# A change to a kernel

A Trainium2 kernel in Tile for eight cores. Each change is traced through the code before it is run; then its result is given, and at the end why.

## The inputs

From the reference program:

~~~python
D_MODEL = 1024
BATCH = 1
SEQ = 1024
DEPTH = 2
N_MIX = 2
N_RWKV = (DEPTH + 1) // 2
N_ATTN = DEPTH // 2
N_VRES = max(N_RWKV - 1, 0)
RWKV_HEAD = 64
RWKV_HEADS = D_MODEL // RWKV_HEAD
DECAY_LORA = 64
ICLR_LORA = 64
VRES_LORA = 32
GATE_LORA = 128
GN_EPS = 64e-5
HEAD_DIM = 64
N_Q_HEADS = D_MODEL // HEAD_DIM
N_KV_HEADS = 4
GROUP = N_Q_HEADS // N_KV_HEADS
QKV_DIM = (N_Q_HEADS + 2 * N_KV_HEADS) * HEAD_DIM
WINDOW = 128
BLOCK = 128
ROPE_THETA = 500000.0
ROPE_DIM = HEAD_DIM // 4
D_FF = ((8 * D_MODEL // 3 + 255) // 256) * 256
RMS_EPS = 1e-6
kernel_name = "hybrid_rwkv7_swa_sink_swiglu_sandwich"
_drawn_inputs = setup_float32
def setup_float32(seed: int = 0) -> dict:
    key = jax.random.key(0)
    ks = iter(jax.random.split(key, 40))
    D, H, N = D_MODEL, RWKV_HEADS, RWKV_HEAD
    nrm = lambda shape, scale: scale * jax.random.normal(next(ks), shape, jnp.float32)
    return {
        "x": nrm((BATCH, SEQ, D), 1.0),
        "norm_g": 1.0 + nrm((DEPTH, 4, D), 0.05),
        "rwkv_x_mix": jax.random.uniform(next(ks), (N_RWKV, 6, D), jnp.float32),
        "rwkv_w_rkv": nrm((N_RWKV, 3, D, D), D ** -0.5),
        "rwkv_w0": jax.random.uniform(next(ks), (N_RWKV, D), jnp.float32, -6.5, -1.5),
        "rwkv_w1": nrm((N_RWKV, D, DECAY_LORA), D ** -0.5),
        "rwkv_w2": nrm((N_RWKV, DECAY_LORA, D), 0.1 * DECAY_LORA ** -0.5),
        "rwkv_a0": nrm((N_RWKV, D), 0.1),
        "rwkv_a1": nrm((N_RWKV, D, ICLR_LORA), D ** -0.5),
        "rwkv_a2": nrm((N_RWKV, ICLR_LORA, D), 0.5 * ICLR_LORA ** -0.5),
        "rwkv_v0": 1.0 + nrm((N_VRES, D), 0.1),
        "rwkv_v1": nrm((N_VRES, D, VRES_LORA), D ** -0.5),
        "rwkv_v2": nrm((N_VRES, VRES_LORA, D), 0.5 * VRES_LORA ** -0.5),
        "rwkv_g1": nrm((N_RWKV, D, GATE_LORA), D ** -0.5),
        "rwkv_g2": nrm((N_RWKV, GATE_LORA, D), GATE_LORA ** -0.5),
        "rwkv_k_k": 0.85 + nrm((N_RWKV, D), 0.05),
        "rwkv_k_a": 1.0 + nrm((N_RWKV, D), 0.05),
        "rwkv_r_k": -0.04 + nrm((N_RWKV, H, N), 0.05),
        "rwkv_lnx_w": 1.0 + nrm((N_RWKV, D), 0.05),
        "rwkv_lnx_b": nrm((N_RWKV, D), 0.02),
        "rwkv_w_o": nrm((N_RWKV, D, D), D ** -0.5),
        "attn_w_qkv": nrm((N_ATTN, D, QKV_DIM), D ** -0.5),
        "attn_b_qkv": nrm((N_ATTN, QKV_DIM), 0.02),
        "attn_sinks": nrm((N_ATTN, N_Q_HEADS), 1.0),
        "attn_w_o": nrm((N_ATTN, N_Q_HEADS * HEAD_DIM, D), (N_Q_HEADS * HEAD_DIM) ** -0.5),
        "attn_b_o": nrm((N_ATTN, D), 0.02),
        "ffn_w_gate_up": nrm((DEPTH, D, 2 * D_FF), D ** -0.5),
        "ffn_w_down": nrm((DEPTH, D_FF, D), D_FF ** -0.5),
    }
def setup_float32(seed=0):
    import zlib
    import numpy as np
    out = dict(_drawn_inputs(seed))
    spreads = {}
    factors = {'rwkv_w1': 8.0, 'rwkv_w2': 8.0, 'attn_sinks': 6.84}
    for name, (base, spread) in spreads.items():
        noise = np.random.default_rng([zlib.crc32(name.encode()), seed]).standard_normal(out[name].shape)
        drawn = base * np.exp(spread * noise) if base else spread * noise
        out[name] = __import__('jax').numpy.asarray(drawn.astype(out[name].dtype))
    for name, factor in factors.items():
        out[name] = (out[name] * factor).astype(out[name].dtype)
    return out
def setup_inputs():
    return {k: jnp.asarray(v).astype(jnp.bfloat16) for k, v in setup_float32(0).items()}
~~~

## The kernel

This version passes the check below. Parts that the changes do not touch are left out, as marked.

~~~python
import numpy as np
import ml_dtypes
import concourse.bass as bass
import concourse.tile as tile
from concourse import mybir
from concourse.kernels.custom_comms.mesh import tile_mesh_allgather_device, tile_mesh_alltoall_device
BF = mybir.dt.bfloat16
F32 = mybir.dt.float32
ACT = mybir.ActivationFunctionType
ALU = mybir.AluOpType
AX = mybir.AxisListType
GROUPS = [list(range(8))]
C8 = ("core_a", "core_b", "hbm")
P = 128
D = 1024
FF = 2816
REXP = 56
NWA = 5
NWC = 3
REF = REXP * float(np.log(2.0))
C0 = -0.5 * float(np.exp(-0.5))
def input_shard_spec():
# ... lines 23 to 49 left out
    hs = np.zeros((128, 2), np.float32)
# ... lines 51 to 53 left out
    return np.concatenate(cols, axis=1).astype(ml_dtypes.bfloat16)
def _rope():
    pos = np.arange(1024, dtype=np.float32)
    inv = (np.float32(500000.0) ** (-np.arange(0, 16, 2, dtype=np.float32) / np.float32(16.0))).astype(np.float32)
    ang = (pos[:, None] * inv[None, :]).astype(np.float32)
    return np.concatenate([np.cos(ang), np.sin(ang)], axis=1).astype(np.float32)
def _amask():
    q = np.arange(128)[:, None]
    kj = np.arange(256)[None, :]
    rel = q + 128 - kj
    band = (rel >= 0) & (rel < 128)
    out = np.zeros((8, 128, 256), np.float32)
    for c in range(8):
        ok = band & ((c > 0) | (kj >= 128))
        out[c] = np.where(ok, 0.0, -1e30)
    return out.astype(ml_dtypes.bfloat16)
def kernel(tc, ins, outs):
    nc = tc.nc
    V, S, G, T, SY = nc.vector, nc.scalar, nc.gpsimd, nc.tensor, nc.sync
    def act(out, in_, func=ACT.Copy, **kw):
        return S.activation(out, in_, func, **kw)
    cst_d = nc.inline_tensor(_consts(), "cst_tab")
    rope_d = nc.inline_tensor(_rope(), "rope_tab")
# ... lines 77 to 80 left out
    pid = SY.partition_id()
    pidv = V.partition_id()
    x = ins["x"]
    import contextlib
    es = contextlib.ExitStack()
    with es:
        cp = es.enter_context(tc.sbuf_pool(name="cp", bufs=1))
# ... lines 88 to 92 left out
        def pbank(dt=F32):
            return ps1.tile([P, 512 if dt == F32 else 1024], dt, name="pj", tag="pj")
        bk = {"p": psA}
        def cbank(dt=F32):
            return bk["p"].tile([P, 512 if dt == F32 else 1024], dt, name="cj", tag="cj")
        NCST = 128 * 12 + 512 + 2
        cst = cp.tile([P, NCST], BF, name="cst")
        IDN = cst[:, 0:128]
        NDG = cst[:, 128:256]
        GM = cst[:, 256:768]
        M8 = cst[:, 768:896]
        LV = {b: cst[:, 896 + 128 * i: 1024 + 128 * i] for i, b in enumerate((8, 16, 32, 64))}
        BON = cst[:, 1408:1536]
        SCM = cst[:, 1536:2048]
        HS = cst[:, 2048:2050]
        wk_cm = tc.sbuf_pool(name="wk", bufs=1)
        wk = wk_cm.__enter__()
        wa2 = wk.tile([P, 128], BF, name="wa2")
        g2 = wk.tile([P, 128], BF, name="g2")
        prf = wk.tile([P, 12], F32, name="prf")
        Sbd = [wk.tile([P, 128], BF, name=f"Sbd{c}") for c in range(8)]
        Abd = [wk.tile([P, 128], BF, name=f"Abd{c}") for c in range(8)]
        ysend = wk.tile([P, 8, 128], BF, name="ysend")
        outs_h = []
        for hf in range(2):
            outs_h.append(dict(
                v=wk.tile([P, 512], BF, name=f"v{hf}"), bt=wk.tile([P, 512], BF, name=f"bt{hf}"),
                kt=wk.tile([P, 512], BF, name=f"kt{hf}"), ar=wk.tile([P, 4, 2, 128], BF, name=f"ar{hf}"),
                gt=wk.tile([P, 512], BF, name=f"gt{hf}"), bv=wk.tile([P, 512], BF, name=f"bv{hf}"),
                eC=wk.tile([P, 4], F32, name=f"eC{hf}"), pC=wk.tile([P, 4], F32, name=f"pC{hf}")))
        pre_cm = tc.sbuf_pool(name="pre", bufs=1, side="right")
        pre = pre_cm.__enter__()
        hT = [pre.tile([P, 8, 516], BF, name=f"hT{h}") for h in range(2)]
        W1 = pre.tile([P, 8, 384], BF, name="W1")
        W2 = pre.tile([P, 8, 384], BF, name="W2")
        lor = pre.tile([P, 8, 256], BF, name="lor")
# ... lines 129 to 132 left out
        xo = cp.tile([P, D], BF, name="xo")
        xpr = xp.tile([1, D], BF, name="xpr")
        raws = [None] * 6
        def ldraw(j):
            w_ = 64 if j in (3, 4) else 128
            r_ = xp.tile([P, 8, w_], BF, name=f"raw{j}")
            src = ins["rwkv_w_rkv"][0, j] if j < 3 else ins[{3: "rwkv_w1", 4: "rwkv_a1", 5: "rwkv_g1"}[j]][0]
            SY.dma_start(out=r_[:], in_=src.rearrange("(p k) n -> p k n", k=8))
            raws[j] = r_
        SY.dma_start(out=xo[:], in_=x[0, bass.ds(pid * 128, 128), :])
        SY.dma_start(out=xpr[:], in_=x[0, bass.ds((pid * 128 + 1023) % 1024, 1), :])
        pmk = xp.tile([1, 1], F32, name="pmk")
        SY.dma_start(out=pmk[:], in_=pm_d[bass.ds(pid * 128, 1), :])
        mixt = xp.tile([P, 6, 8], BF, name="mixt")
        S.dma_start(out=mixt[:], in_=ins["rwkv_x_mix"][0].rearrange("j (p k) -> p j k", k=8))
        gnt = xp.tile([P, 8], BF, name="gnt")
        S.dma_start(out=gnt[:], in_=ins["norm_g"][0, 0, :].rearrange("(p k) -> p k", k=8))
        S.dma_start(out=cst[:, 0:128], in_=cst_d[:, 0:128])
        for j in (1, 0, 2, 3, 4, 5):
            ldraw(j)
        prm = xp.tile([P, 7], BF, name="prm")
        for i, n in enumerate(["rwkv_w0", "rwkv_a0", "rwkv_k_k", "rwkv_k_a", "rwkv_lnx_w", "rwkv_lnx_b"]):
            SY.dma_start(out=prm[:, i:i + 1], in_=ins[n].rearrange("o p -> p o"))
        SY.dma_start(out=prm[:, 6:7], in_=ins["rwkv_r_k"][0].flatten().rearrange("(p o) -> p o", o=1))
        SY.dma_start(out=wa2[0:64, :], in_=ins["rwkv_w2"][0])
        SY.dma_start(out=wa2[64:128, :], in_=ins["rwkv_a2"][0])
        SY.dma_start(out=g2[:], in_=ins["rwkv_g2"][0])
        SY.dma_start(out=cst[:, 128:NCST], in_=cst_d[:, 128:NCST])
        gate = {"ap": None}
        def slot(pool):
            w = pool.tile([P, 8, D], BF, name="w", tag="w")
            if gate["ap"] is not None:
                G.tensor_copy(w[0:1, 0, 0:1], gate["ap"])
                G.tensor_copy(w[0:1, 0, 512:513], gate["ap"])
            return w
        def ld_rows(pool, src, r0, nt):
            w = slot(pool)
            SY.dma_start(out=w[:, 0:nt, :], in_=src[r0:r0 + nt * 128, :].rearrange("(k p) n -> p k n", p=P))
            return w
        def ld_gu(pool, l, n):
            w = slot(pool)
            wd = 512 if n < 5 else 256
            src = ins["ffn_w_gate_up"][l].rearrange("(k p) n -> p k n", k=8)
            SY.dma_start(out=w[:, :, 0:wd], in_=src[:, :, n * 512:n * 512 + wd])
            SY.dma_start(out=w[:, :, 512:512 + wd], in_=src[:, :, FF + n * 512:FF + n * 512 + wd])
            return w
        def ld_qkv(pool, c0, cn):
            w = slot(pool)
            src = ins["attn_w_qkv"][0].rearrange("(k p) n -> p k n", k=8)
            SY.dma_start(out=w[:, :, 0:cn], in_=src[:, :, c0:c0 + cn])
            return w
# ... lines 184 to 191 left out
        state = {"next": 0}
        def prefetch(pool):
            if state["next"] < len(jobs):
                queue.append((jobs[state["next"]](pool), pool))
                state["next"] += 1
        freed = []
        def take():
            w, pool = queue.pop(0)
            freed.append(pool)
            return w
        def refill():
            while freed:
                prefetch(freed.pop(0))
        rb = cp.tile([P, 2], F32, name="rb")
        V.memset(rb[:, 0:1], REF)
        V.memset(rb[:, 1:2], -REF)
        nh = cp.tile([P, 16], F32, name="nh")
        G.memset(nh[:], -0.5)
        ph5 = cp.tile([P, 1], F32, name="ph5")
        G.memset(ph5[:], 0.5)
        mg = xp.tile([P, 2, 6, 8], F32, name="mg")
# ... lines 213 to 215 left out
        scr = xp.tile([P, D], BF, name="scr")
        scr2 = xp.tile([1, D], BF, name="scr2")
        ssx = xp.tile([P, 2], F32, name="ssx")
        rsx = xp.tile([P, 2], F32, name="rsx")
        WL = xp.tile([P, 2, 8, 256], BF, name="WL")
        V.memset(ssx[:], 0.0)
        hb = xp.tile([P, D], BF, name="hb")
        hs_ = [xp.tile([P, 516], BF, name=f"hs{i}") for i in range(2)]
        def scl(dst, src, j, v, on_act, ks=range(8)):
            for k in ks:
                sc_ = mg[:, v, j, k:k + 1]
                if on_act:
                    act(dst(k), src[:, k, :], ACT.Copy, scale=sc_)
                else:
                    V.tensor_scalar(dst(k), src[:, k, :], sc_, None, ALU.mult)
        def sclw(j, v, ks=range(8)):
            W_ = (W1, W2)[v]
            scl(lambda k: W_[:, k, j * 128:(j + 1) * 128], raws[j], j, v, (j, v) in ((1, 1), (2, 1)), ks)
# ... lines 234 to 272 left out
        mine = xp.tile([P, 256], BF, name="mine")
# ... lines 274 to 280 left out
        thg = xp.tile([P, 128], BF, name="thg")
# ... lines 282 to 292 left out
        bonr = wk.tile([P, 128], BF, name="bonr")
        V.tensor_scalar(bonr[:], BON, rkp, None, ALU.mult)
        ng8 = xp.tile([8, D], BF, name="ng8")
        SY.dma_start(out=ng8[:], in_=ins["norm_g"].rearrange("l n d -> (l n) d"))
        gT = cp.tile([P, 8, 8], F32, name="gT")
# ... lines 298 to 304 left out
        sf0 = wk.tile([P, 64], F32, name="sf0")
        V.memset(sf0[:], 0.0)
        sb0 = wk.tile([P, 64], BF, name="sb0")
# ... lines 308 to 310 left out
        def h1(shape, dt, name, bufs=1):
            return hp.tile(shape, dt, name=name, bufs=bufs)
        def proj(hf, m):
            pp = pbank()
            for k in range(8):
                o = (k % 4) * 129
                hh = hT[k // 4][:, 4 * hf:4 * hf + 4, :]
                T.matmul(pp[:], W1[:, k, m * 128:(m + 1) * 128], hh[:, :, o + 1:o + 129], start=(k == 0), stop=False)
                T.matmul(pp[:], W2[:, k, m * 128:(m + 1) * 128], hh[:, :, o:o + 128], start=False, stop=(k == 7))
            return pp
        H = [dict(), dict()]
        def projk(hf):
            pk = proj(hf, 1)
            kkr = h1([P, 512], BF, "kkr", 2)
            act(kkr[:], pk[:], ACT.Copy, scale=kkp)
            k0 = h1([P, 512], BF, "k0", 2)
            V.tensor_copy(k0[:], pk[:])
            ksq = h1([P, 512], BF, "ksq", 2)
            G.tensor_tensor(ksq[:], kkr[:], kkr[:], ALU.mult)
            H[hf].update(kkr=kkr, k0=k0, ksq=ksq)
        def projr(hf):
            pr = proj(hf, 0)
            r_ = h1([P, 512], BF, "r_", 2)
            act(r_[:], pr[:])
            H[hf]["r"] = r_
        def projv(hf):
            pv = proj(hf, 2)
            act(outs_h[hf]["v"][:], pv[:])
        def kss(hf):
            pss = pbank()
            for j in range(4):
                T.matmul(pss[:, 2 * j:2 * j + 2], H[hf]["ksq"][:, j * 128:(j + 1) * 128], HS, start=True, stop=True)
            rk8 = h1([P, 8], F32, "rk8")
            V.tensor_scalar(rk8[:], pss[:, 0:8], 1e-24, None, ALU.max)
            G.tensor_tensor(rk8[:], rk8[:], nh[:, 0:8], ALU.pow)
            rkb = h1([P, 8, 64], BF, "rkb")
            V.tensor_copy(rkb[:], rk8[:].unsqueeze(2).to_broadcast([P, 8, 64]))
            H[hf]["rkb"] = rkb
# ... lines 349 to 362 left out
        def kkn_(hf):
            rkb = H[hf]["rkb"]
            prs = pbank()
            for j in range(4):
                T.matmul(prs[:, j * 128:(j + 1) * 128], rkb[:, 2 * j:2 * j + 2, :].rearrange("p a b -> p (a b)"), IDN, start=True, stop=True)
            kkn = h1([P, 512], BF, "kkn")
            V.tensor_tensor(kkn[:], H[hf]["kkr"][:], prs[:], ALU.mult)
            H[hf]["kkn"] = kkn
        def elem(hf):
            A = outs_h[hf]
# ... lines 373 to 399 left out
        def bonus(hf):
            A = outs_h[hf]
            rkk = h1([P, 512], BF, "ksq", 2)
            G.tensor_tensor(rkk[:], H[hf]["r"][:], H[hf]["k"][:], ALU.mult)
            pb = pbank()
            T.matmul(pb[:], bonr[:], rkk[:], start=True, stop=True)
            V.tensor_tensor(A["bv"][:], A["v"][:], pb[:], ALU.mult)
            pg = pbank()
            T.matmul(pg[:], g2[:], lor[:, 4 * hf:4 * hf + 4, 128:256], start=True, stop=True)
            act(A["gt"][:], pg[:])
        idb = IDN.unsqueeze(1).to_broadcast([P, 2, 128])
        def bc2(m):
            return m.unsqueeze(1).to_broadcast([P, 2, 128])
        def flat(t_):
            n = len(t_.shape)
            return t_[:].rearrange("p a b -> p (a b)" if n == 3 else "p a b c -> p (a b c)")
        C = [dict() for _ in range(8)]
        SL = [slice(j % 4 * 128, j % 4 * 128 + 128) for j in range(8)]
        def O(j, n):
            return outs_h[j // 4][n]
        def solve(js, ck):
            def h5():
                return ck.tile([P, 2, 128], BF, name="h5", bufs=12)
            def t4():
                return ck.tile([P, 2, 2, 128], BF, name="tt", bufs=8)
            for j in js:
                g = ck.tile([P, 2, 4, 128], BF, name="g")
# ... lines 427 to 438 left out
                gi = ck.tile([P, 2, 128], BF, name="gi")
# ... lines 440 to 470 left out
            for j in js:
                dg = ck.tile([P, 128], BF, name="dg", bufs=2)
# ... lines 473 to 478 left out
                tk = ck.tile([P, 3, 128], BF, name="tk")
                nc.any.tensor_copy(flat(tk), tp[:, 0:384])
                yr = ck.tile([P, 2, 128], BF, name="yr")
# ... lines 482 to 523 left out
            for j in js:
# ... lines 525 to 528 left out
                wu = ck.tile([P, 2, 2, 64], BF, name="wu")
                nc.any.tensor_copy(flat(wu), pw[:, 0:256])
                C[j]["wu"] = wu
            for j in js:
# ... lines 533 to 541 left out
                zt = ck.tile([P, 128], BF, name="zt")
                V.scalar_tensor_tensor(zt[:], O(j, "ar")[:, j % 4, 1, :], float(2.0 ** -REXP), pz2[:, 0:128], ALU.mult, ALU.add)
                C[j]["zt"] = zt
        def carry(js, ck):
            for c in js:
# ... lines 547 to 556 left out
                sb = ck.tile([P, 64], BF, name="sbf")
                V.scalar_tensor_tensor(sb[:], chain["sf"][:], pC, pst[:, 0:64], ALU.mult, ALU.add)
                sf = ck.tile([P, 64], F32, name="sf")
# ... lines 560 to 564 left out
        def yout(js, ck):
            st = []
            for q in range(0, len(js), 2):
# ... lines 568 to 577 left out
                bs = ck.tile([P, 4, 6], F32, name="bs", bufs=2)
                mv = ck.tile([P, 4, 2], F32, name="mv", bufs=2)
# ... lines 580 to 583 left out
                rg = ck.tile([P, 4], F32, name="rg", bufs=2)
                V.tensor_scalar(rg[:], mv[:, :, 1], 64e-5, None, ALU.add)
                G.tensor_tensor(rg[:], rg[:], nh[:, 0:4], ALU.pow)
                yc = ck.tile([P, 4, 64], BF, name="yc", bufs=2)
                V.tensor_tensor(yc[:], py[:, 0:256].rearrange("p (a k) -> p a k", k=64), mv[:, :, 0].unsqueeze(2).to_broadcast([P, 4, 64]), ALU.subtract)
                st.append((js[q], rg, yc))
            for c, rg, yc in st:
# ... lines 591 to 594 left out
                yl = ck.tile([P, 256], BF, name="yl", bufs=2)
# ... lines 596 to 599 left out
        with tc.manual_schedule(engines={mybir.EngineType.PE}):
# ... lines 601 to 609 left out
        gbc = cp.tile([P, 4, D], BF, name="gbc")
        gate["ap"] = hold["tha"][0:1, 0:1]
        for _ in range(NWA):
# ... lines 613 to 615 left out
        for i, (l, n) in enumerate(((0, 1), (0, 3), (1, 1), (1, 3))):
            SY.dma_start(out=gbc[:, i, :], in_=ins["norm_g"][l, n:n + 1, :].to_broadcast([P, D]))
        rope = cp.tile([P, 16], F32, name="rope")
        SY.dma_start(out=rope[:], in_=rope_d[bass.ds(pid * 128, 128), :])
        amask = cp.tile([P, 256], BF, name="amask")
        SY.dma_start(out=amask[:], in_=am_d[bass.ds(pid, 1), :, :].rearrange("o p f -> p (o f)"))
        sinkb = cp.tile([P, 16], BF, name="sinkb")
        SY.dma_start(out=sinkb[:], in_=ins["attn_sinks"][0:1, :].to_broadcast([P, 16]))
        ckA_cm = tc.sbuf_pool(name="ckA", bufs=4, reuse_waits="tile")
        ckA = ckA_cm.__enter__()
        projr(1)
# ... lines 627 to 638 left out
        pp_cm.__exit__(None, None, None)
        psB_cm = tc.psum_pool(name="psB", bufs=4, reuse_waits="tile")
        wpB = es.enter_context(tc.sbuf_pool(name="wpB", bufs=1, side="right", reuse_waits="tile"))
        ckB_cm = tc.sbuf_pool(name="ckB", bufs=4, side="right", reuse_waits="tile")
        psB = psB_cm.__enter__()
        bk["p"] = psB
# ... lines 645 to 649 left out
        yT = cp.tile([P, 8, 128], BF, name="yT")
# ... lines 651 to 656 left out
        ps = es.enter_context(tc.psum_pool(name="ps", bufs=8, reuse_waits="tile"))
        def bank(dt=F32):
            return ps.tile([P, 512 if dt == F32 else 1024], dt, name="pst", tag="ps")
        wpC = es.enter_context(tc.sbuf_pool(name="wpC", bufs=NWC, reuse_waits="tile"))
        for _ in range(NWC):
            prefetch(wpC)
        ap_ = es.enter_context(tc.sbuf_pool(name="tp", bufs=1, reuse_waits="tile"))
        tp2 = es.enter_context(tc.sbuf_pool(name="tp2", bufs=2, reuse_waits="tile"))
        brow = ap_.tile([65, 1536], BF, name="brow")
        SY.dma_start(out=brow[0:1, :], in_=ins["attn_b_qkv"][0:1, :])
        SY.dma_start(out=brow[64:65, 0:1024], in_=ins["attn_b_o"][0:1, :])
        one = ap_.tile([65, 128], BF, name="one")
        V.memset(one[:], 1.0)
        def post(pp, gi, xin, xinb, xname, gp):
            ss = tp2.tile([P, 2], F32, name="ss")
            sc = ap_.tile([P, D], BF, name="sc")
            for n in range(2):
                act(sc[:, n * 512:(n + 1) * 512], pp[n][:], ACT.Square, scale=1.0 / 32.0, accum_out=ss[:, n:n + 1])
            r = tp2.tile([P, 1], F32, name="rstd")
            V.tensor_scalar(r[:], ss[:, 0:1], ss[:, 1:2], 1e-6, ALU.add, ALU.add)
            G.tensor_tensor(r[:], r[:], nh[:, 0:1], ALU.pow)
            tmp = ap_.tile([P, D], BF, name="tmp")
            for n in range(2):
                cs = slice(n * 512, (n + 1) * 512)
                V.scalar_tensor_tensor(tmp[:, cs], pp[n][:], r[:], gbc[:, gi, cs], ALU.mult, ALU.mult)
            if xname is None:
                return tmp
            hTt = ap_.tile([P, 8, 128], BF, name="hTt")
            for n in range(2):
                pt = bank()
                for i in range(4):
                    k = 4 * n + i
                    T.matmul(pt[:, i * 128:(i + 1) * 128], xinb[:, k * 128:(k + 1) * 128], IDN, start=True, stop=False)
                    T.matmul(pt[:, i * 128:(i + 1) * 128], tmp[:, k * 128:(k + 1) * 128], IDN, start=False, stop=True)
                if n == 0:
                    V.tensor_tensor(hTt[:, 0:4, :], pt[:].rearrange("p (k t) -> p k t", k=4), gT[:, 0:4, gp].unsqueeze(2).to_broadcast([P, 4, 128]), ALU.mult)
                else:
                    for i in range(4):
                        act(hTt[:, 4 + i, :], pt[:, i * 128:(i + 1) * 128], ACT.Copy, scale=gT[:, 4 + i, gp:gp + 1])
            xn = ap_.tile([P, D], F32, name=xname)
            V.tensor_tensor(xn[:, 0:512], tmp[:, 0:512], xin[:, 0:512], ALU.add)
            V.tensor_tensor(xn[:, 512:1024], tmp[:, 512:1024], xin[:, 512:1024], ALU.add)
            s2 = tp2.tile([P, 4], F32, name="s2")
            sc = ap_.tile([P, D], BF, name="sc")
            act(sc[:], xn[:], ACT.Square, scale=1.0 / 32.0, accum_out=s2[:, 0:1])
            V.tensor_scalar(s2[:, 0:1], s2[:, 0:1], 1e-6, None, ALU.add)
            G.tensor_tensor(s2[:, 1:2], s2[:, 0:1], nh[:, 0:1], ALU.pow)
            xb = ap_.tile([P, D], BF, name="xb")
            G.tensor_copy(xb[:], xn[:])
            return xn, xb, hTt, s2
        def ffn(hTt, s2, l, extra=None):
            fcm = tc.sbuf_pool(name=f"ff{l}", bufs=2, reuse_waits="tile")
            fp = fcm.__enter__()
            V.tensor_scalar(s2[:, 2:3], s2[:, 1:2], 0.5, None, ALU.mult)
            V.tensor_scalar(s2[:, 3:4], s2[:, 1:2], s2[:, 2:3], None, ALU.mult)
            aT = fp.tile([P, 22, 128], BF, name="aT", bufs=1)
            t2s = [None] * 6
            def tr(n):
                wd = 512 if n < 5 else 256
                pt = bank(BF)
                for i in range(wd // 128):
                    T.transpose(pt[:, i * 128:(i + 1) * 128], t2s[n][:, i * 128:(i + 1) * 128], IDN)
                act(aT[:, n * 4:n * 4 + wd // 128, :].rearrange("p a t -> p (a t)"), pt[:, 0:wd])
            for n in range(6):
# ... lines 721 to 728 left out
                th = fp.tile([P, 512], BF, name="th")
                act(th[:, 0:wd], pgt[:, 0:wd], ACT.Tanh, scale=s2[:, 2:3])
                t2 = fp.tile([P, 512], BF, name="t2", bufs=3)
# ... lines 732 to 738 left out
            def dn(n, ks):
                for k in ks:
                    T.matmul(pd[n][:], aT[:, k, :], wd_[k // 8][:, k % 8, n * 512:(n + 1) * 512], start=(k == 0), stop=(k == 21))
# ... lines 742 to 748 left out
        po = [bank(), bank()]
# ... lines 750 to 753 left out
        x1, xb1, hTt, s2 = post(po, 0, xo, xo, "x1", 2)
        pd = ffn(hTt, s2, 0)
        halo_pool = freed.pop()
        x2, xb2, hTt, s2 = post(pd, 1, x1, xb1, "x2", 4)
        acm = tc.sbuf_pool(name="at", bufs=1, reuse_waits="tile")
        at = acm.__enter__()
        wq = [take(), take()]
        kk_ = at.tile([P, 4, 64], BF, name="kk_")
        qq = at.tile([P, 16, 64], BF, name="qq")
        snd = at.tile([P, 512], BF, name="snd")
        halo = slot(halo_pool)
        qT = at.tile([P, 8, 128], BF, name="qT")
        sdr = at.tile([1, 128], BF, name="sdr")
        rs_ = at.tile([P, 16], F32, name="rs_")
        pq_ = {}
        def mm(n):
            pq = bank()
            pq_[n] = pq
            for k in range(8):
                w = wq[1][:, k, n * 512:(n + 1) * 512] if n < 2 else wq[0][:, k, 0:512]
                T.matmul(pq[:], hTt[:, k, :], w, start=(k == 0), stop=False)
        def bias(n):
            T.matmul(pq_[n][:], sdr[:], brow[0:1, n * 512:(n + 1) * 512], start=False, stop=True)
        def rope_(n):
            pq = pq_[n]
            if n == 2:
                src = [pq[:, 0:256].rearrange("p (a h e) -> p a h e", a=1, e=64)]
                dst = [kk_[:].unsqueeze(1)]
            else:
                src = [pq[:].rearrange("p (v j e) -> p v j e", v=2, e=64)[:, v:v + 1] for v in range(2)]
                dst = [qq[:, 8 * n:8 * n + 8, :].rearrange("p (j v) e -> p v j e", v=2)[:, v:v + 1] for v in range(2)]
            for s_, d_ in zip(src, dst):
                s_, d_ = s_[:, 0], d_[:, 0]
                act(d_[:, :, 16:64], s_[:, :, 16:64], ACT.Copy, scale=s2[:, 1:2])
            cb = rs_[:, 0:8].unsqueeze(1).to_broadcast([P, 4, 8])
            sb_ = rs_[:, 8:16].unsqueeze(1).to_broadcast([P, 4, 8])
            for s_, d_ in zip(src, dst):
                s_, d_ = s_[:, 0], d_[:, 0]
                rt = at.tile([P, 4, 4, 8], F32, name="ropet", bufs=2)
                V.tensor_tensor(rt[:, 0], s_[:, :, 0:8], cb, ALU.mult)
                V.tensor_tensor(rt[:, 1], s_[:, :, 8:16], sb_, ALU.mult)
                V.tensor_tensor(rt[:, 2], s_[:, :, 8:16], cb, ALU.mult)
                V.tensor_tensor(rt[:, 3], s_[:, :, 0:8], sb_, ALU.mult)
                V.tensor_tensor(d_[:, :, 0:8], rt[:, 0], rt[:, 1], ALU.subtract)
                V.tensor_tensor(d_[:, :, 8:16], rt[:, 2], rt[:, 3], ALU.add)
        def trq(n):
            pqt = bank(BF)
            for i in range(4):
                T.transpose(pqt[:, i * 128:(i + 1) * 128], qq[:, 8 * n + 2 * i:8 * n + 2 * i + 2, :].rearrange("p a e -> p (a e)"), IDN)
            V.tensor_copy(qT[:, 4 * n:4 * n + 4, :].rearrange("p a t -> p (a t)"), pqt[:, 0:512])
        mm(2)
        sdb = at.tile([P, 1], BF, name="sdb")
        G.tensor_tensor(s2[:, 2:3], s2[:, 0:1], ph5[:, 0:1], ALU.pow)
        V.tensor_copy(sdb[:], s2[:, 2:3])
        psd = bank()
        T.matmul(psd[0:1, 0:128], sdb[:], IDN, start=True, stop=True)
        V.tensor_copy(sdr[:], psd[0:1, 0:128])
        V.tensor_scalar(rs_[:], rope[:], s2[:, 1:2], None, ALU.mult)
        with tc.manual_schedule(engines={mybir.EngineType.PE}):
            bias(2)
            mm(0)
            bias(0)
            rope_(2)
            act(snd[:, 256:512], pq_[2][:, 256:512], ACT.Copy, scale=s2[:, 1:2])
            pkt = bank(BF)
            for b_ in range(2):
                T.transpose(pkt[:, b_ * 128:(b_ + 1) * 128], kk_[:, 2 * b_:2 * b_ + 2, :].rearrange("p a e -> p (a e)"), IDN)
            V.tensor_copy(snd[:, 0:256], pkt[:, 0:256])
            mm(1)
            bias(1)
            rope_(0)
            trq(0)
            rope_(1)
            trq(1)
        tile_mesh_allgather_device(tc, halo[:, :, 0:512], snd[:], "R p f -> S p R f", replica_groups=GROUPS)
        gate["ap"] = snd[0:1, 0:1]
        refill()
        gate["ap"] = None
        prv = at.tile([P, 512], BF, name="prv")
        V.tensor_copy(prv[:], halo[:, bass.ds((pidv + 7) % 8, 1), 0:512].rearrange("p o f -> p (o f)"))
        prefetch(halo_pool)
        nsk = at.tile([P, 16], F32, name="nsk")
        V.tensor_scalar(nsk[:], sinkb[:], -1.0, None, ALU.mult)
        mx = at.tile([P, 16], F32, name="mx")
        nmx = at.tile([P, 16], F32, name="nmx")
        den = at.tile([P, 16], F32, name="den")
        es_ = at.tile([P, 16], F32, name="es_")
        ob = at.tile([P, 16, 64], BF, name="ob")
        oT = at.tile([P, 8, 128], BF, name="oT")
        sb4, pes, pts4, po2 = {}, {}, {}, {}
        def score(v):
            hs = slice(64 * (v % 2), 64 * (v % 2) + 64)
            kc = slice((v // 2) * 128, (v // 2) * 128 + 128)
            bb = [bank(), bank()]
            for d in range(2):
                T.matmul(bb[d][:], IDN, amask[:].unsqueeze(1).to_broadcast([P, 2, 256]), start=True, stop=False, skip_group_check=True)
                for i in range(2):
                    q = qT[hs, 4 * (v // 2) + 2 * d + i, :]
                    T.matmul(bb[d][:, i * 256 + 128:i * 256 + 256], q, snd[hs, kc], start=False, stop=False, skip_group_check=True)
            for d in range(2):
                for i in range(2):
                    q = qT[hs, 4 * (v // 2) + 2 * d + i, :]
                    T.matmul(bb[d][:, i * 256:i * 256 + 128], q, prv[hs, kc], start=False, stop=True, skip_group_check=True)
            sb4[v] = bb
        def soft(v):
            bb = sb4[v]
            pe_ = at.tile([P, 4, 256], BF, name="pe", bufs=2)
            pes[v] = pe_
            for d in range(2):
                vs = slice(4 * v + 2 * d, 4 * v + 2 * d + 2)
                V.tensor_reduce(mx[:, vs], bb[d][:].rearrange("p (i k) -> p i k", i=2), AX.X, ALU.max)
                V.scalar_tensor_tensor(nmx[:, vs], mx[:, vs], -0.125, nsk[:, vs], ALU.mult, ALU.min)
                for i in range(2):
                    c = 4 * v + 2 * d + i
                    act(pe_[:, 2 * d + i, :], bb[d][:, i * 256:(i + 1) * 256], ACT.Exp, scale=0.125, bias=nmx[:, c:c + 1], accum_out=den[:, c:c + 1])
        def tr4(v):
            pe_ = pes[v]
            ppt = bank(BF)
            for e in range(4):
                for i in range(2):
                    o = e * 256 + i * 128
                    T.transpose(ppt[:, o:o + 128], pe_[:, e, i * 128:(i + 1) * 128], IDN)
            pT = at.tile([P, 4, 256], BF, name="pT", bufs=2)
            V.tensor_copy(pT[:].rearrange("p e k -> p (e k)"), ppt[:])
            pts4[v] = pT
        def av(v):
            pT = pts4[v]
            if v % 2 == 0:
                po2[v // 2] = bank()
            for e in range(4):
                o = (v % 2) * 256 + e * 64
                od = po2[v // 2][:, o:o + 64]
                T.matmul(od, pT[:, e, 0:128], prv[:, 256 + v * 64:256 + v * 64 + 64], start=True, stop=False, skip_group_check=True)
                T.matmul(od, pT[:, e, 128:256], snd[:, 256 + v * 64:256 + v * 64 + 64], start=False, stop=True, skip_group_check=True)
        def fin_half(i):
            cs = slice(8 * i, 8 * i + 8)
            V.tensor_tensor(es_[:, cs], nmx[:, cs], nsk[:, cs], ALU.subtract)
            act(es_[:, cs], es_[:, cs], ACT.Exp)
            V.tensor_tensor(den[:, cs], den[:, cs], es_[:, cs], ALU.add)
            V.reciprocal(den[:, cs], den[:, cs])
            V.tensor_tensor(ob[:, cs, :], po2[i][:].rearrange("p (h e) -> p h e", e=64), den[:, cs].unsqueeze(2).to_broadcast([P, 8, 64]), ALU.mult)
            pot = bank(BF)
            for j in range(4):
                T.transpose(pot[:, j * 128:(j + 1) * 128], ob[:, 8 * i + 2 * j:8 * i + 2 * j + 2, :].rearrange("p a e -> p (a e)"), IDN)
            V.tensor_copy(oT[:, 4 * i:4 * i + 4, :].rearrange("p a t -> p (a t)"), pot[:, 0:512])
        score(0)
        score(1)
        soft(0)
        tr4(0)
        score(2)
        soft(1)
        av(0)
        tr4(1)
        score(3)
        soft(2)
        av(1)
        tr4(2)
        fin_half(0)
        soft(3)
        av(2)
        tr4(3)
        av(3)
        fin_half(1)
        w = take()
        po = [bank(), bank()]
        for n in range(2):
            T.matmul(po[n][:], one[64:65, :], brow[64:65, n * 512:(n + 1) * 512], start=True, stop=False)
            for r in range(8):
                T.matmul(po[n][:], oT[:, r, :], w[:, r, n * 512:(n + 1) * 512], start=False, stop=(r == 7))
        refill()
        acm.__exit__(None, None, None)
        x3, xb3, hTt, s2 = post(po, 2, x2, xb2, "x1", 6)
        pd = ffn(hTt, s2, 1)
        tmp = post(pd, 3, x3, None, None, None)
        xb = ap_.tile([P, D], BF, name="xb")
        V.tensor_tensor(xb[:, 0:512], tmp[:, 0:512], x3[:, 0:512], ALU.add)
        V.tensor_tensor(xb[:, 512:1024], tmp[:, 512:1024], x3[:, 512:1024], ALU.add)
        fin = slot(wpA)
        tile_mesh_allgather_device(tc, fin[:], xb[:], "R p f -> S p R f", replica_groups=GROUPS)
        SY.dma_start(out=outs[0][0].rearrange("(r p) d -> p r d", p=P), in_=fin[:])
~~~

## The check

Each version is built for the chip and then run in the instruction-level simulator with its race detector on. The run must end, and the outputs must be finite and agree with the reference within bounds. A version can fail by a data race, a semaphore race, a deadlock, NaN or inf, wrong values, a read of memory that it has not written, or a refusal by the build. The simulator fills memory that was never written with NaN and refuses most reads of bytes that still belong to an earlier tile. Tile gives a tile its slot at its first write; tiles of one tag take their slots in the order in which the code first writes them, while other ready work may be reordered; a deadlock over slots is found when the kernel is built.

## Change 1, to the kernel above

~~~diff
--- before.py
+++ after.py
@@ -56,7 +56,8 @@
     pos = np.arange(1024, dtype=np.float32)
     inv = (np.float32(500000.0) ** (-np.arange(0, 16, 2, dtype=np.float32) / np.float32(16.0))).astype(np.float32)
     ang = (pos[:, None] * inv[None, :]).astype(np.float32)
-    return np.concatenate([np.cos(ang), np.sin(ang)], axis=1).astype(np.float32)
+    c, s = np.cos(ang), np.sin(ang)
+    return np.concatenate([c, c, s, s], axis=1).astype(np.float32)
 def _amask():
     q = np.arange(128)[:, None]
     kj = np.arange(256)[None, :]
@@ -207,8 +208,6 @@
         V.memset(rb[:, 1:2], -REF)
         nh = cp.tile([P, 16], F32, name="nh")
         G.memset(nh[:], -0.5)
-        ph5 = cp.tile([P, 1], F32, name="ph5")
-        G.memset(ph5[:], 0.5)
         mg = xp.tile([P, 2, 6, 8], F32, name="mg")
         gn6 = gnt[:].unsqueeze(1).to_broadcast([P, 6, 8])
         V.tensor_tensor(mg[:, 1], mixt[:], gn6, ALU.mult)
@@ -615,8 +614,8 @@
         G.tensor_copy(gbc[0:1, :, 0:1], hold["tha"][0:1, 0:4].unsqueeze(2))
         for i, (l, n) in enumerate(((0, 1), (0, 3), (1, 1), (1, 3))):
             SY.dma_start(out=gbc[:, i, :], in_=ins["norm_g"][l, n:n + 1, :].to_broadcast([P, D]))
-        rope = cp.tile([P, 16], F32, name="rope")
-        SY.dma_start(out=rope[:], in_=rope_d[bass.ds(pid * 128, 128), :])
+        rope2 = cp.tile([P, 2, 16], F32, name="rope2")
+        SY.dma_start(out=rope2[:].rearrange("p a b -> p (a b)"), in_=rope_d[bass.ds(pid * 128, 128), :])
         amask = cp.tile([P, 256], BF, name="amask")
         SY.dma_start(out=amask[:], in_=am_d[bass.ds(pid, 1), :, :].rearrange("o p f -> p (o f)"))
         sinkb = cp.tile([P, 16], BF, name="sinkb")
@@ -654,7 +653,12 @@
         wk_cm.__exit__(None, None, None)
         psB_cm.__exit__(None, None, None)
         psA_cm.__exit__(None, None, None)
-        ps = es.enter_context(tc.psum_pool(name="ps", bufs=8, reuse_waits="tile"))
+        pw_ = es.enter_context(tc.psum_pool(name="pw", bufs=1, reuse_waits="tile"))
+        ps = es.enter_context(tc.psum_pool(name="ps", bufs=7, reuse_waits="tile"))
+        junk = pw_.tile([P, 512], F32, name="junk")
+        def warm(n):
+            for _ in range(n):
+                T.matmul(junk[:], IDN, gbc[:, 0, 0:512], start=True, stop=True)
         def bank(dt=F32):
             return ps.tile([P, 512 if dt == F32 else 1024], dt, name="pst", tag="ps")
         wpC = es.enter_context(tc.sbuf_pool(name="wpC", bufs=NWC, reuse_waits="tile"))
@@ -662,12 +666,15 @@
             prefetch(wpC)
         ap_ = es.enter_context(tc.sbuf_pool(name="tp", bufs=1, reuse_waits="tile"))
         tp2 = es.enter_context(tc.sbuf_pool(name="tp2", bufs=2, reuse_waits="tile"))
-        brow = ap_.tile([65, 1536], BF, name="brow")
-        SY.dma_start(out=brow[0:1, :], in_=ins["attn_b_qkv"][0:1, :])
-        SY.dma_start(out=brow[64:65, 0:1024], in_=ins["attn_b_o"][0:1, :])
-        one = ap_.tile([65, 128], BF, name="one")
+        brow = ap_.tile([1, 1024], BF, name="brow")
+        SY.dma_start(out=brow[:], in_=ins["attn_b_o"][0:1, :])
+        bqk = ap_.tile([P, 1536], BF, name="bqk")
+        SY.dma_start(out=bqk[:], in_=ins["attn_b_qkv"][0:1, :].to_broadcast([P, 1536]))
+        one = ap_.tile([1, 128], BF, name="one")
         V.memset(one[:], 1.0)
         def post(pp, gi, xin, xinb, xname, gp):
+            if xname is not None:
+                warm(8)
             ss = tp2.tile([P, 2], F32, name="ss")
             sc = ap_.tile([P, D], BF, name="sc")
             for n in range(2):
@@ -760,112 +767,82 @@
         wq = [take(), take()]
         kk_ = at.tile([P, 4, 64], BF, name="kk_")
         qq = at.tile([P, 16, 64], BF, name="qq")
-        snd = at.tile([P, 512], BF, name="snd")
+        snd = at.tile([P, 516], BF, name="snd")
         halo = slot(halo_pool)
         qT = at.tile([P, 8, 128], BF, name="qT")
-        sdr = at.tile([1, 128], BF, name="sdr")
-        rs_ = at.tile([P, 16], F32, name="rs_")
+        G.memset(snd[:, 256:516].rearrange("p (v e) -> p v e", e=65)[:, :, 64:65], 1.0)
+        nsk = at.tile([P, 16], F32, name="nsk")
+        V.tensor_scalar(nsk[:], sinkb[:], -1.0, None, ALU.mult)
         pq_ = {}
         def mm(n):
             pq = bank()
             pq_[n] = pq
             for k in range(8):
                 w = wq[1][:, k, n * 512:(n + 1) * 512] if n < 2 else wq[0][:, k, 0:512]
-                T.matmul(pq[:], hTt[:, k, :], w, start=(k == 0), stop=False)
-        def bias(n):
-            T.matmul(pq_[n][:], sdr[:], brow[0:1, n * 512:(n + 1) * 512], start=False, stop=True)
-        def rope_(n):
-            pq = pq_[n]
-            if n == 2:
-                src = [pq[:, 0:256].rearrange("p (a h e) -> p a h e", a=1, e=64)]
-                dst = [kk_[:].unsqueeze(1)]
-            else:
-                src = [pq[:].rearrange("p (v j e) -> p v j e", v=2, e=64)[:, v:v + 1] for v in range(2)]
-                dst = [qq[:, 8 * n:8 * n + 8, :].rearrange("p (j v) e -> p v j e", v=2)[:, v:v + 1] for v in range(2)]
-            for s_, d_ in zip(src, dst):
-                s_, d_ = s_[:, 0], d_[:, 0]
-                act(d_[:, :, 16:64], s_[:, :, 16:64], ACT.Copy, scale=s2[:, 1:2])
-            cb = rs_[:, 0:8].unsqueeze(1).to_broadcast([P, 4, 8])
-            sb_ = rs_[:, 8:16].unsqueeze(1).to_broadcast([P, 4, 8])
-            for s_, d_ in zip(src, dst):
-                s_, d_ = s_[:, 0], d_[:, 0]
-                rt = at.tile([P, 4, 4, 8], F32, name="ropet", bufs=2)
-                V.tensor_tensor(rt[:, 0], s_[:, :, 0:8], cb, ALU.mult)
-                V.tensor_tensor(rt[:, 1], s_[:, :, 8:16], sb_, ALU.mult)
-                V.tensor_tensor(rt[:, 2], s_[:, :, 8:16], cb, ALU.mult)
-                V.tensor_tensor(rt[:, 3], s_[:, :, 0:8], sb_, ALU.mult)
-                V.tensor_tensor(d_[:, :, 0:8], rt[:, 0], rt[:, 1], ALU.subtract)
-                V.tensor_tensor(d_[:, :, 8:16], rt[:, 2], rt[:, 3], ALU.add)
+                T.matmul(pq[:], hTt[:, k, :], w, start=(k == 0), stop=(k == 7))
+        def rope_(t, nh_):
+            cb = rope2[:, 0].unsqueeze(1).to_broadcast([P, nh_, 16])
+            sb_ = rope2[:, 1].unsqueeze(1).to_broadcast([P, nh_, 16])
+            rt = at.tile([P, 2, 8, 16], F32, name="ropet", bufs=2)
+            V.tensor_tensor(rt[:, 0, 0:nh_], t[:, :, 0:16], cb, ALU.mult)
+            V.tensor_tensor(rt[:, 1, 0:nh_], t[:, :, 0:16], sb_, ALU.mult)
+            V.tensor_tensor(t[:, :, 0:8], rt[:, 0, 0:nh_, 0:8], rt[:, 1, 0:nh_, 8:16], ALU.subtract)
+            V.tensor_tensor(t[:, :, 8:16], rt[:, 0, 0:nh_, 8:16], rt[:, 1, 0:nh_, 0:8], ALU.add)
+        def qevac(n):
+            V.scalar_tensor_tensor(qq[:, 8 * n:8 * n + 8, :].rearrange("p a e -> p (a e)"), pq_[n][:], s2[:, 1:2], bqk[:, n * 512:(n + 1) * 512], ALU.mult, ALU.add)
+            rope_(qq[:, 8 * n:8 * n + 8, :], 8)
         def trq(n):
             pqt = bank(BF)
             for i in range(4):
-                T.transpose(pqt[:, i * 128:(i + 1) * 128], qq[:, 8 * n + 2 * i:8 * n + 2 * i + 2, :].rearrange("p a e -> p (a e)"), IDN)
-            V.tensor_copy(qT[:, 4 * n:4 * n + 4, :].rearrange("p a t -> p (a t)"), pqt[:, 0:512])
-        mm(2)
-        sdb = at.tile([P, 1], BF, name="sdb")
-        G.tensor_tensor(s2[:, 2:3], s2[:, 0:1], ph5[:, 0:1], ALU.pow)
-        V.tensor_copy(sdb[:], s2[:, 2:3])
-        psd = bank()
-        T.matmul(psd[0:1, 0:128], sdb[:], IDN, start=True, stop=True)
-        V.tensor_copy(sdr[:], psd[0:1, 0:128])
-        V.tensor_scalar(rs_[:], rope[:], s2[:, 1:2], None, ALU.mult)
-        with tc.manual_schedule(engines={mybir.EngineType.PE}):
-            bias(2)
-            mm(0)
-            bias(0)
-            rope_(2)
-            act(snd[:, 256:512], pq_[2][:, 256:512], ACT.Copy, scale=s2[:, 1:2])
-            pkt = bank(BF)
-            for b_ in range(2):
-                T.transpose(pkt[:, b_ * 128:(b_ + 1) * 128], kk_[:, 2 * b_:2 * b_ + 2, :].rearrange("p a e -> p (a e)"), IDN)
-            V.tensor_copy(snd[:, 0:256], pkt[:, 0:256])
-            mm(1)
-            bias(1)
-            rope_(0)
-            trq(0)
-            rope_(1)
-            trq(1)
-        tile_mesh_allgather_device(tc, halo[:, :, 0:512], snd[:], "R p f -> S p R f", replica_groups=GROUPS)
-        gate["ap"] = snd[0:1, 0:1]
-        refill()
-        gate["ap"] = None
-        prv = at.tile([P, 512], BF, name="prv")
-        V.tensor_copy(prv[:], halo[:, bass.ds((pidv + 7) % 8, 1), 0:512].rearrange("p o f -> p (o f)"))
-        prefetch(halo_pool)
-        nsk = at.tile([P, 16], F32, name="nsk")
-        V.tensor_scalar(nsk[:], sinkb[:], -1.0, None, ALU.mult)
+                T.transpose(pqt[:, i * 128:(i + 1) * 128], qq[:, 8 * n:8 * n + 8, :].rearrange("p (v j) e -> p j v e", v=2)[:, i], IDN)
+            act(qT[:, 4 * n:4 * n + 4, :].rearrange("p a t -> p (a t)"), pqt[:, 0:512])
+        prv = at.tile([P, 516], BF, name="prv")
+        mxo = at.tile([P, 16], F32, name="mxo")
         mx = at.tile([P, 16], F32, name="mx")
+        nm1 = at.tile([P, 16], F32, name="nm1")
         nmx = at.tile([P, 16], F32, name="nmx")
         den = at.tile([P, 16], F32, name="den")
         es_ = at.tile([P, 16], F32, name="es_")
         ob = at.tile([P, 16, 64], BF, name="ob")
         oT = at.tile([P, 8, 128], BF, name="oT")
-        sb4, pes, pts4, po2 = {}, {}, {}, {}
-        def score(v):
-            hs = slice(64 * (v % 2), 64 * (v % 2) + 64)
-            kc = slice((v // 2) * 128, (v // 2) * 128 + 128)
+        sb4, pes, pts4, pov = {}, {}, {}, {}
+        def heads(v):
+            return slice(64 * (v % 2), 64 * (v % 2) + 64), slice((v // 2) * 128, (v // 2) * 128 + 128)
+        def own(v):
+            hs, kc = heads(v)
             bb = [bank(), bank()]
             for d in range(2):
                 T.matmul(bb[d][:], IDN, amask[:].unsqueeze(1).to_broadcast([P, 2, 256]), start=True, stop=False, skip_group_check=True)
                 for i in range(2):
                     q = qT[hs, 4 * (v // 2) + 2 * d + i, :]
                     T.matmul(bb[d][:, i * 256 + 128:i * 256 + 256], q, snd[hs, kc], start=False, stop=False, skip_group_check=True)
+            sb4[v] = bb
+        def vmax(dst, v, a, b_):
+            for d in range(2):
+                V.tensor_reduce(dst[:, 4 * v + 2 * d:4 * v + 2 * d + 2], sb4[v][d][:].rearrange("p (i k) -> p i k", i=2)[:, :, a:b_], AX.X, ALU.max)
+        def far(v):
+            hs, kc = heads(v)
             for d in range(2):
                 for i in range(2):
                     q = qT[hs, 4 * (v // 2) + 2 * d + i, :]
-                    T.matmul(bb[d][:, i * 256:i * 256 + 128], q, prv[hs, kc], start=False, stop=True, skip_group_check=True)
-            sb4[v] = bb
+                    T.matmul(sb4[v][d][:, i * 256:i * 256 + 128], q, prv[hs, kc], start=False, stop=True, skip_group_check=True)
+        def fmax(v):
+            vs = slice(4 * v, 4 * v + 4)
+            if v < 3:
+                vmax(mx, v, 0, 128)
+                V.scalar_tensor_tensor(nmx[:, vs], mx[:, vs], -0.125, nm1[:, vs], ALU.mult, ALU.min)
+            else:
+                vmax(mx, v, 0, 256)
+                V.scalar_tensor_tensor(nmx[:, vs], mx[:, vs], -0.125, nsk[:, vs], ALU.mult, ALU.min)
+            G.tensor_tensor(es_[:, vs], nmx[:, vs], nsk[:, vs], ALU.subtract)
         def soft(v):
-            bb = sb4[v]
             pe_ = at.tile([P, 4, 256], BF, name="pe", bufs=2)
             pes[v] = pe_
-            for d in range(2):
-                vs = slice(4 * v + 2 * d, 4 * v + 2 * d + 2)
-                V.tensor_reduce(mx[:, vs], bb[d][:].rearrange("p (i k) -> p i k", i=2), AX.X, ALU.max)
-                V.scalar_tensor_tensor(nmx[:, vs], mx[:, vs], -0.125, nsk[:, vs], ALU.mult, ALU.min)
-                for i in range(2):
-                    c = 4 * v + 2 * d + i
-                    act(pe_[:, 2 * d + i, :], bb[d][:, i * 256:(i + 1) * 256], ACT.Exp, scale=0.125, bias=nmx[:, c:c + 1], accum_out=den[:, c:c + 1])
+            for e in range(4):
+                c = 4 * v + e
+                if e == 1:
+                    act(es_[:, 4 * v:4 * v + 4], es_[:, 4 * v:4 * v + 4], ACT.Exp)
+                act(pe_[:, e, :], sb4[v][e // 2][:, (e % 2) * 256:(e % 2) * 256 + 256], ACT.Exp, scale=0.125, bias=nmx[:, c:c + 1])
         def tr4(v):
             pe_ = pes[v]
             ppt = bank(BF)
@@ -878,48 +855,98 @@
             pts4[v] = pT
         def av(v):
             pT = pts4[v]
-            if v % 2 == 0:
-                po2[v // 2] = bank()
+            pv = bank()
+            pov[v] = pv
+            o = 256 + v * 65
             for e in range(4):
-                o = (v % 2) * 256 + e * 64
-                od = po2[v // 2][:, o:o + 64]
-                T.matmul(od, pT[:, e, 0:128], prv[:, 256 + v * 64:256 + v * 64 + 64], start=True, stop=False, skip_group_check=True)
-                T.matmul(od, pT[:, e, 128:256], snd[:, 256 + v * 64:256 + v * 64 + 64], start=False, stop=True, skip_group_check=True)
-        def fin_half(i):
-            cs = slice(8 * i, 8 * i + 8)
-            V.tensor_tensor(es_[:, cs], nmx[:, cs], nsk[:, cs], ALU.subtract)
-            act(es_[:, cs], es_[:, cs], ACT.Exp)
-            V.tensor_tensor(den[:, cs], den[:, cs], es_[:, cs], ALU.add)
-            V.reciprocal(den[:, cs], den[:, cs])
-            V.tensor_tensor(ob[:, cs, :], po2[i][:].rearrange("p (h e) -> p h e", e=64), den[:, cs].unsqueeze(2).to_broadcast([P, 8, 64]), ALU.mult)
+                T.matmul(pv[:, e * 65:e * 65 + 65], pT[:, e, 0:128], prv[:, o:o + 65], start=True, stop=False, skip_group_check=True)
+                T.matmul(pv[:, e * 65:e * 65 + 65], pT[:, e, 128:256], snd[:, o:o + 65], start=False, stop=True, skip_group_check=True)
+        def fin(v):
+            vs = slice(4 * v, 4 * v + 4)
+            p3 = pov[v][:, 0:260].rearrange("p (h e) -> p h e", e=65)
+            V.tensor_tensor(den[:, vs], p3[:, :, 64], es_[:, vs], ALU.add)
+            V.reciprocal(den[:, vs], den[:, vs])
+            V.tensor_tensor(ob[:, vs, :], p3[:, :, 0:64], den[:, vs].unsqueeze(2).to_broadcast([P, 4, 64]), ALU.mult)
+        def tro(v):
             pot = bank(BF)
-            for j in range(4):
-                T.transpose(pot[:, j * 128:(j + 1) * 128], ob[:, 8 * i + 2 * j:8 * i + 2 * j + 2, :].rearrange("p a e -> p (a e)"), IDN)
-            V.tensor_copy(oT[:, 4 * i:4 * i + 4, :].rearrange("p a t -> p (a t)"), pot[:, 0:512])
-        score(0)
-        score(1)
-        soft(0)
-        tr4(0)
-        score(2)
-        soft(1)
-        av(0)
-        tr4(1)
-        score(3)
-        soft(2)
-        av(1)
-        tr4(2)
-        fin_half(0)
-        soft(3)
-        av(2)
-        tr4(3)
-        av(3)
-        fin_half(1)
-        w = take()
-        po = [bank(), bank()]
-        for n in range(2):
-            T.matmul(po[n][:], one[64:65, :], brow[64:65, n * 512:(n + 1) * 512], start=True, stop=False)
-            for r in range(8):
-                T.matmul(po[n][:], oT[:, r, :], w[:, r, n * 512:(n + 1) * 512], start=False, stop=(r == 7))
+            for j in range(2):
+                T.transpose(pot[:, j * 128:(j + 1) * 128], ob[:, 4 * v + 2 * j:4 * v + 2 * j + 2, :].rearrange("p a e -> p (a e)"), IDN)
+            (act if v < 3 else V.tensor_copy)(oT[:, 2 * v:2 * v + 2, :].rearrange("p a t -> p (a t)"), pot[:, 0:256])
+        po = []
+        def oproj(v, w):
+            for n in range(2):
+                if v == 0:
+                    po.append(bank())
+                    T.matmul(po[n][:], one[:], brow[:, n * 512:(n + 1) * 512], start=True, stop=False)
+                for r in (2 * v, 2 * v + 1):
+                    T.matmul(po[n][:], oT[:, r, :], w[:, r, n * 512:(n + 1) * 512], start=False, stop=(r == 7))
+        with tc.manual_schedule(engines={mybir.EngineType.PE, mybir.EngineType.DVE, mybir.EngineType.Activation}):
+            mm(2)
+            V.scalar_tensor_tensor(kk_[:].rearrange("p a e -> p (a e)"), pq_[2][:, 0:256], s2[:, 1:2], bqk[:, 1024:1280], ALU.mult, ALU.add)
+            rope_(kk_[:], 4)
+            mm(0)
+            pkt = bank(BF)
+            for b_ in range(2):
+                T.transpose(pkt[:, b_ * 128:(b_ + 1) * 128], kk_[:, 2 * b_:2 * b_ + 2, :].rearrange("p a e -> p (a e)"), IDN)
+            V.scalar_tensor_tensor(snd[:, 256:516].rearrange("p (v e) -> p v e", e=65)[:, :, 0:64], pq_[2][:, 256:512].rearrange("p (v e) -> p v e", e=64),
+                                   s2[:, 1:2], bqk[:, 1280:1536].rearrange("p (v e) -> p v e", e=64), ALU.mult, ALU.add)
+            act(snd[:, 0:256], pkt[:, 0:256])
+            mm(1)
+            qevac(0)
+            qevac(1)
+            trq(0)
+            own(0)
+            own(1)
+            vmax(mxo, 0, 128, 256)
+            trq(1)
+            own(2)
+            vmax(mxo, 1, 128, 256)
+            vmax(mxo, 2, 128, 256)
+            V.scalar_tensor_tensor(nm1[:, 0:12], mxo[:, 0:12], -0.125, nsk[:, 0:12], ALU.mult, ALU.min)
+            warm(6)
+            tile_mesh_allgather_device(tc, halo[:, :, 0:516], snd[:], "R p f -> S p R f", replica_groups=GROUPS)
+            gate["ap"] = snd[0:1, 0:1]
+            refill()
+            gate["ap"] = None
+            V.tensor_copy(prv[:], halo[:, bass.ds((pidv + 7) % 8, 1), 0:516].rearrange("p o f -> p (o f)"))
+            prefetch(halo_pool)
+            far(0)
+            far(1)
+            far(2)
+            fmax(0)
+            fmax(1)
+            soft(0)
+            fmax(2)
+            own(3)
+            far(3)
+            soft(1)
+            warm(2)
+            tr4(0)
+            fmax(3)
+            warm(2)
+            av(0)
+            soft(2)
+            tr4(1)
+            fin(0)
+            warm(2)
+            av(1)
+            tro(0)
+            fin(1)
+            tr4(2)
+            soft(3)
+            w = take()
+            oproj(0, w)
+            av(2)
+            tro(1)
+            fin(2)
+            oproj(1, w)
+            tr4(3)
+            tro(2)
+            av(3)
+            oproj(2, w)
+            fin(3)
+            tro(3)
+            oproj(3, w)
         refill()
         acm.__exit__(None, None, None)
         x3, xb3, hTt, s2 = post(po, 2, x2, xb2, "x1", 6)
~~~

### Trace

1. The hunks, in order.
 - `_rope` returns `[c, c, s, s]`, so the table is 32 columns wide.
 - `ph5` is removed.
 - `rope` becomes `rope2` [P,2,16].
 - PSUM: pool `pw` (1 bank, `junk`) plus `ps` cut from 8 to 7 banks, and `warm(n)`.
 - `brow`/`one` move to partition 0 and `bqk` [P,1536] is new.
 - `post` calls `warm(8)`.
 - `snd`/`prv` grow to 516 columns with ones columns; `sdr`, `rs_`, `sdb`, `psd` go; QKV evacuation, rope and `trq` are rewritten.
 - Scores split into `own`/`far`, with `vmax`, `fmax`, and `soft` without `accum_out`.
 - `av`, `fin`, `tro`, `oproj` work per v, all in one manual schedule of PE, DVE and Activation, with the allgather inside it.

2. Rope table. `rope_d[bass.ds(pid * 128, 128), :]` now gives [128,32], and the flattened `rope2` takes 32. `rope2[:, 0]` is cos twice, `rope2[:, 1]` sin twice. In `rope_`, out[0:8] = `rt[:,0,..,0:8]` − `rt[:,1,..,8:16]` = x1·cos − x2·sin, and out[8:16] = x2·cos + x1·sin. The in-place writes to `t` come after both products were taken from it. This is the old formula.

3. Removed names. Do any printed readers of `ph5`, `rs_`, `sdr` or `rope` remain? `ph5` fed only `s2[:, 2:3]` for `sdb`; that block goes whole. The old bias went in multiplied by the standard deviation and was then scaled by `s2[:, 1:2]`. The new form is `pq_*s2[:,1:2] + bqk`, which is equal. `mm` now ends with `stop=(k == 7)`, matching the absent bias matmul. Closed.

4. `bqk` columns: q is 0..1023 through `n*512`, K is 1024:1280, V is 1280:1536, as in the old row. Its DMA has the broadcast form used by `gbc`. `brow` [1,1024] and `one` [1,128] both start at partition 0, a legal K=1 pair.

5. Head order. `qq` is now natural: 8n+4v'+j. `trq` takes `"p (v j) e -> p j v e"` at i, so columns 0–63 come from v'=0 and 64–127 from v'=1. For n=1, i=2 these are heads 10 and 14, landing in `qT[:, 6, :]` partitions 0–63 and 64–127. `own(2)` reads `qT[0:64, 4+2d+i]`; d=1,i=0 gives 6, head 10 = 4·2+2. Right.
 Is the operand legal? It is [128,2,64], dim 0 is the partition, and the later steps (256 and 1 elements) stay in the row. It names 128 columns, matching the output. Elsewhere transpose inputs were flattened, and these two dims cannot be merged. The Trainium skill's SBUF page gives an operand a start and step/count pairs for up to four dims, so the encoding holds it. Whether the builder asks for a 2-D input is not printed, so a small risk of refusal stays.

6. Ones columns. `snd[:, 256:516]` viewed at e=65 puts ones at 320, 385, 450, 515 by `G.memset`; V writes the 64 others of each group, and ACT writes 0:256. All 516 columns are written before the allgather. `halo[:, :, 0:516]` fits inside 1024, and the DVE copy fills all of `prv`. `av(v)` reads `o = 256 + v*65`, width 65; for v=3 it is 451:516. In bounds, and column 64 yields the sum of probabilities.

7. `slot` may write element 512 of row 0 through the gate, which now lies inside the gathered range. Is that a new race? Element 0 of the same row lay in the range already, so the tile-level order must already cover such a write. The collective's insides are not shown, including whether it issues on DVE or ACT. Every ACT and DVE instruction ahead of it in code order is fed by work before it, so program order there would not block it.

8. PSUM space: 1 + 7 = 8 banks, equal to the old total. Slots by hand:
 - `pq2`, `pq0`, `pkt`, `pq1`, `pqt0`, own(0)×2 make seven. own(1) needs two: `pq2` and `pkt` are released by the `snd` writes, and `qevac` frees `pq0`/`pq1`; none waits on later PE work.
 - own(0..2) hold six, and `pqt1` makes seven.
 - own(3) needs two with one free, so it waits on `soft(0)`. That needs `far(0)` and `fmax(0)`, both ahead of own(3). The bank pair returns.
 - tr4(0) takes the seventh; av(0) waits for the pT0 copy or `soft(1)`, neither behind av(0).
 - At av(2): sb4[3]×2, po×2, ppt2, pv2 is six, and tro(1) seven. tr4(3) waits on soft(3), whose `fmax(3)` is long past.
 No cycle over banks.

9. Cross-engine order. DVE: pT0, fmax(3), pT1, fin(0), fin(1), pT2. PE: tr4(0), av(0), tr4(1), av(1), tro(0), tr4(2). ACT: soft(0), soft(1), soft(2), tro(0) copy, soft(3). fin(1) needs av(1), which needs pT1, already earlier on DVE. tro(0) needs fin(0), behind pT1 only. `pe` has two buffers: soft(2) needs tr4(0), soft(3) needs tr4(1), both ahead. oproj(0) needs tro(0)'s copy, before soft(3) on ACT. No cycle.

10. Mid-group read. `vmax(mxo, v, 128, 256)` reads a bank before `far` adds to columns 0:128. Is the data final? Columns 128:256 got the mask (`start=True` over 512) and the own scores; `far` writes only `0:128` of each half. The skill's PSUM page allows a synchronised read inside a group, and Tile serialises two engines on one bank. Those columns never had their own `stop=True` before either. Closed.

11. Softmax values. `nm1[:, 0:12]` is min(−0.125·own max, −sink); `nmx` mins it with the far max. v=3 takes all 256 and `nsk`. `es_` = nmx + sink, written by GpSimd in SBUF, exponentiated once at e==1. `den` = column 64 + `es_`. `fin` has one PSUM input per instruction. Each `av` start clears bits, not finished data. `oT[2v+j]` holds heads 4v+2j and the next, the order the old `oT[4i+j]` had.

12. `warm`: IDN and `gbc[:, 0, 0:512]` are loaded long before; `junk` has its own bank and no reader. Finite and harmless.

13. SBUF, taking `wpA` as NWA=5 slots: weights 9×16384 = 147456; printed `cp` tiles about 17388; `tp` 2048+3072+256+2048·3+4096·2+2048 = 21760; `tp2` about 56; `at` 512+2048+1032+2048+64+2048+1032+384+2048+2048+4096+4096 = 21456. Total about 208116 of about 212,800. About 4.7 KB is left for padding and unseen `cp` tiles: it fits on the printed lines, not by much.

14. Weighing. No fault follows from a printed line. Remaining risks are refusals: the 3-D transpose input, the tight space, and the collective inside a three-engine manual schedule. The riskiest new access is the early `vmax` of an open bank, closed by `far` writing only `i * 256:i * 256 + 128`. The forecast is a pass.

Verdict before the run: it passes the check (chance of passing: 76 in 100).

### Result

The version was refused by the build.

~~~text
AssertionError: matmul: the stationary operand (lhsT) lowers to [[1024, 128], [256, 2], [1, 64]], which must be a [K, M] pattern with exactly one free dimension (got 3 dims including the partition dim); slice or rearrange lhsT so its free dims merge (the compiler back end: "RHS AP can only have one free dimension")
~~~

## Trying a fix

The message refuses a stationary operand lowered to [[1024, 128], [256, 2], [1, 64]]. That is the input of `T.transpose` in `trq`: `qq` has rows of 1024 elements, v steps four heads (256), e runs over 64. Step 5 wrote down this operand and left its refusal as a small risk. `qevac` now stores heads in natural order, so each pair for `qT` lies four heads apart and cannot merge. One repair is to put heads 8n+i and 8n+4+i side by side before the transpose. Storing them interleaved in `qevac`, one instruction per v, keeps four flat transposes per half; `rope_` treats every head alike. The other printed stationary operands, among them `kk_`, `ob`, `pT`, `oT` and `qT` slices, have one free dimension.

~~~diff
--- before.py
+++ after.py
@@ -790,10 +790,13 @@
             V.tensor_tensor(t[:, :, 8:16], rt[:, 0, 0:nh_, 8:16], rt[:, 1, 0:nh_, 0:8], ALU.add)
         def qevac(n):
-            V.scalar_tensor_tensor(qq[:, 8 * n:8 * n + 8, :].rearrange("p a e -> p (a e)"), pq_[n][:], s2[:, 1:2], bqk[:, n * 512:(n + 1) * 512], ALU.mult, ALU.add)
+            for v in range(2):
+                o = v * 256
+                V.scalar_tensor_tensor(qq[:, 8 * n:8 * n + 8, :].rearrange("p (j v) e -> p v j e", v=2)[:, v], pq_[n][:, o:o + 256].rearrange("p (j e) -> p j e", e=64),
+                                       s2[:, 1:2], bqk[:, n * 512 + o:n * 512 + o + 256].rearrange("p (j e) -> p j e", e=64), ALU.mult, ALU.add)
             rope_(qq[:, 8 * n:8 * n + 8, :], 8)
         def trq(n):
             pqt = bank(BF)
             for i in range(4):
-                T.transpose(pqt[:, i * 128:(i + 1) * 128], qq[:, 8 * n:8 * n + 8, :].rearrange("p (v j) e -> p j v e", v=2)[:, i], IDN)
+                T.transpose(pqt[:, i * 128:(i + 1) * 128], qq[:, 8 * n + 2 * i:8 * n + 2 * i + 2, :].rearrange("p a e -> p (a e)"), IDN)
             act(qT[:, 4 * n:4 * n + 4, :].rearrange("p a t -> p (a t)"), pqt[:, 0:512])
         prv = at.tile([P, 516], BF, name="prv")
~~~

Slot 8n+2j+v now holds head 8n+4v+j, so slots 8n+2i and 8n+2i+1 merge into 128 contiguous columns and `qT` keeps its order. The evacuations use [128, 4, 64] operands, the form of the `snd` write. No tile or bank is added. The refusal came while the code was traced, so it may hide a later one: the SBUF total near 208 KB, the slots, or the allgather inside the three-engine schedule. A pass is still likelier. Chance of passing: 73 in 100.

The patched version passed the check.

The run confirms that the interleaved write in `qevac` and the flattened transpose input cure the refusal, and that no second fault stood behind it for this check; the patched version was not run on a chip. No wait or buffer is added. What it gives up is the single whole-half evacuation: each `qevac` now evacuates its half with two VectorE instructions instead of one, before the call of `rope_`. The two edits, in `qevac` and in `trq`, were tested only together.

## Why change 1 failed

`T.transpose` passes its data as the stationary operand, and the builder's rule, stated by its message, is that this operand must be [K, M] with exactly one free dimension; free dims count as one only when they merge. The kernel before the change was protected because `rope_` wrote `dst` in (j v) order, so `trq` could read two adjacent heads through `"p a e -> p (a e)"`.

On a chip. The build refuses this version, so no program exists and nothing reaches a chip.

The trace in hindsight. Step 5 went wrong. It reached the exact operand, noted that "these two dims cannot be merged", and leaned on "the encoding holds it". That rested on the SBUF page's general start and step/count layout and assumed that the limit for a stationary operand is no tighter. The trace left the builder's rule as "a small risk of refusal".

The printed code gave a strong hint, though not the rule: every other printed transpose input is a flat slice or is flattened by `"p a e -> p (a e)"`, and the kernel before the change permuted heads on the evacuation write so that it could be.

Step 14 listed the 3-D transpose input first among its risks, yet still forecast a pass. The patched version passed with every other part of the change in place, so the other two risks of that step did not come about in this check.

To carry over. When a change gives a transpose's or matmul's stationary operand a new access pattern, as by moving a head permutation into it from an evacuation write, work out its lowered steps and counts: outside `perf_mode=DoubleRow`, free dims that do not merge into one are refused by the builder, even though an access pattern can in general carry more.
